# A change to a kernel

A Trainium2 kernel in raw Bass. Each change is traced through the code before it is run; then its result is given, and at the end why.

## The inputs

From the reference program:

~~~python
D_MODEL = 1024
BATCH = 1
SEQ = 512
DEPTH = 2
CHUNK = 64
N_META = 16
ROPE_THETA = 500000.0
ROPE_FRACTION = 4
NORM_EPS = 1e-6
HGRN_HEADS = 4
HGRN_HEAD_DIM = 128
HGRN_WIDTH = HGRN_HEADS * HGRN_HEAD_DIM
ATT_HEADS = 8
ATT_KV_HEADS = 2
ATT_HEAD_DIM = 64
ATT_GROUP = ATT_HEADS // ATT_KV_HEADS
ATT_WIDTH = ATT_HEADS * ATT_HEAD_DIM
ATT_KV_WIDTH = ATT_KV_HEADS * ATT_HEAD_DIM
IDX_HEADS = 8
IDX_HEAD_DIM = 32
TOPK_MAX = 256
Q_BLOCK = 128
N_BRANCHES = 2
N_GROUPS = 4
EXPERTS_PER_GROUP = 8
N_EXPERTS = N_GROUPS * EXPERTS_PER_GROUP
EXPERT_TOP_K = 2
EXPERT_FF = D_MODEL // 4
IN_SPLITS = (HGRN_WIDTH, HGRN_WIDTH, HGRN_WIDTH, HGRN_WIDTH,
             ATT_WIDTH, ATT_KV_WIDTH, ATT_KV_WIDTH,
             IDX_HEADS * IDX_HEAD_DIM, IDX_HEAD_DIM, IDX_HEADS,
             D_MODEL, D_MODEL)
IN_WIDTH = sum(IN_SPLITS)
kernel_name = "hybrid_hgrn2_dsa_hiermoe_streaming"
_drawn_inputs = setup_inputs
def setup_inputs(seed: int = 0) -> dict:
    key = jax.random.key(seed)
    ks = jax.random.split(key, 20)
    f32 = jnp.float32
    nrm = lambda k, shape, s: jax.random.normal(k, shape, f32) * s
    D = D_MODEL
    return {
        "x": nrm(ks[0], (BATCH, SEQ, D), 1.0),
        "meta_tokens": nrm(ks[1], (N_META, D), 1.0),
        "mix_norm_g": 1.0 + nrm(ks[2], (DEPTH, D), 0.02),
        "w_in": nrm(ks[3], (DEPTH, D, IN_WIDTH), D ** -0.5),
        "hgrn_lb_logits": nrm(ks[4], (DEPTH, HGRN_WIDTH), 0.5),
        "hgrn_norm_g": 1.0 + nrm(ks[5], (DEPTH, HGRN_WIDTH), 0.02),
        "idx_k_norm_g": 1.0 + nrm(ks[6], (DEPTH, IDX_HEAD_DIM), 0.02),
        "w_branch_hgrn": nrm(ks[7], (DEPTH, HGRN_WIDTH, D), HGRN_WIDTH ** -0.5),
        "w_branch_dsa": nrm(ks[8], (DEPTH, ATT_WIDTH, D), ATT_WIDTH ** -0.5),
        "w_out": nrm(ks[9], (DEPTH, D, D), D ** -0.5),
        "ffn_norm_g": 1.0 + nrm(ks[10], (DEPTH, D), 0.02),
        "router_group_w": nrm(ks[11], (DEPTH, D, N_GROUPS), D ** -0.5),
        "router_group_b": nrm(ks[12], (DEPTH, N_GROUPS), 0.01),
        "router_expert_w": nrm(ks[13], (DEPTH, D, N_EXPERTS), D ** -0.5),
        "router_expert_b": nrm(ks[14], (DEPTH, N_EXPERTS), 0.01),
        "w_expert_gate": nrm(ks[15], (DEPTH, N_EXPERTS, D, EXPERT_FF), D ** -0.5),
        "w_expert_up": nrm(ks[16], (DEPTH, N_EXPERTS, D, EXPERT_FF), D ** -0.5),
        "w_expert_down": nrm(ks[17], (DEPTH, N_EXPERTS, EXPERT_FF, D), EXPERT_FF ** -0.5),
        "final_norm_g": 1.0 + nrm(ks[18], (D,), 0.02),
    }
def setup_inputs(seed=0):
    import zlib
    import numpy as np
    out = dict(_drawn_inputs(seed))
    spreads = {}
    factors = {}
    for name, (base, spread) in spreads.items():
        noise = np.random.default_rng([zlib.crc32(name.encode()), seed]).standard_normal(out[name].shape)
        drawn = base * np.exp(spread * noise) if base else spread * noise
        out[name] = __import__('jax').numpy.asarray(drawn.astype(out[name].dtype))
    for name, factor in factors.items():
        out[name] = (out[name] * factor).astype(out[name].dtype)
    return out
~~~

## The kernel

This version passes the check below. Parts that the changes do not touch are left out, as marked.

~~~python
from contextlib import ExitStack
import concourse.bass as bass
# ... lines 3 to 8 stand in the diff
ACT = mybir.ActivationFunctionType
AX = mybir.AxisListType.X
P = 128
D = 1024
KC = D // P
SEQ, NMETA = 512, 16
LT = SEQ + NMETA
# ... lines 16 to 26 left out
NE = NG * EPG
FF = D // 4
SLOTS = 64
# ... lines 30 to 36 left out
CHUNKS = ["k3", "k2", "k1", "hi", "hf", "hq", "hg", "ga0", "ga1", "wa", "gb0", "gb1", "wb", "wo0", "wo1", "ro"]
LEVELS = 8
def plan_jobs():
    jobs, last = [], {}
# ... lines 41 to 45 left out
        last[c] = add(*[(c, i) for i in range(NT)])
    add(*[(n, i) for i in range(NT) for n in ("it", "at")])
    for c in ("hf", "hq"):
        last[c] = add(*[(c, j) for j in range(HH)])
# ... lines 50 to 75 left out
    add(("rank",), ("slot",))
    return {j: n for n, j in enumerate(jobs)}, last
# ... lines 78 to 80 left out
DVE_OPS, ACT_OPS = 268, 14
PER = dict(
    pe_done=NJ, dve=DVE_OPS, act=ACT_OPS, ss_ready=0, rms_ready=2, xn_ready=2 * NT, ksq_ready=1,
# ... lines 84 to 98 stand in the diff
def freed_at(job):
    return f"free{JOBS[job] % 4}", JOBS[job] // 4 + 1
PTS = [(i, g, k) for i in range(NT) for g in range(2) for k in range(i + 1)]
PT_COUNT = {b: len([x for x in PTS[:n + 1] if x[2] < x[0]]) for n, b in enumerate(PTS)}
def shape_constants():
    def rope(hd):
        rot = hd // 4
        inv = np.float32(500000.0) ** (-np.arange(0, rot, 2, dtype=np.float32) / np.float32(rot))
        ang = np.arange(LT, dtype=np.float32)[:, None] * inv[None, :]
        out = np.zeros((P, 2, NT, rot // 2), np.float32)
# ... lines 109 to 115 left out
    for l in range(1, LEVELS):
        half = 2 ** (l - 1)
        lv[:, l] = (s // (2 * half) == t // (2 * half)) & (s % (2 * half) < half) & (t % (2 * half) >= half)
    cols = [
        np.eye(P), np.ones((P, P)), (s < t),
        rope(AD), rope(ID),
        np.broadcast_to(np.arange(64.0), (P, 64)), np.broadcast_to(np.arange(NBLK, dtype=float), (P, NBLK)),
        np.broadcast_to(np.arange(NE, dtype=float), (P, NE)),
        np.broadcast_to(np.arange(NG, 0, -1.0), (P, NG)), np.broadcast_to(np.arange(EPG, 0, -1.0), (P, EPG)),
        np.broadcast_to(SLOTS * np.arange(1.0, KMAX + 1), (P, KMAX)),
# ... lines 126 to 139 stand in the diff
        h = sb("resid", [P, NT, D])
        xnT = sb("xnT", [P, KC, LT])
        gu_ring = sb("gu_ring", [P, 2, 4096])
        dn_ring = sb("dn_ring", [P, 2, 2048])
        r1 = sb("r1", [P, 3 * 2560])
        pr = sb("pr", [P, 4224])
        r2 = sb("r2", [P, 3168 + 1584 + 2560])
# ... lines 147 to 149 left out
        ptb = sb("ptb", [P, 2, 1024])
# ... lines 151 to 153 left out
        small = sb("small", [P, 1300])
        qtok = r1[:, 0:NT * 1064].rearrange("p (i n) -> p i n", i=NT)
        hq, hk, hb = (r1[:, n * 2560:(n + 1) * 2560].rearrange("p (h j t) -> p h j t", h=HH, j=NT) for n in range(3))
# ... lines 157 to 165 stand in the diff
        rt = pr[:, 1920:4224]
        ebuf, qe, ke = (pr[:, n * 1280:(n + 1) * 1280].rearrange("p (u t) -> p u t", u=2) for n in range(3))
        osq = pr[:, 0:2560].rearrange("p (h t) -> p h t", h=HH)
        pb = pr[:, :].rearrange("p (h t) -> p h t", h=8)
        sgb = pb
        aqk = r2[:, 0:3168].rearrange("p (c t) -> p c t", c=6)
        ixT = r2[:, 3168:4752].rearrange("p (c t) -> p c t", c=3)
        kwT = r2[:, 3168:4192].rearrange("p (u n) -> p u n", u=2)
# ... lines 174 to 179 stand in the diff
        at_ = [0]
# ... lines 181 to 188 stand in the diff
        def tiny(n):
            at_[0] += n
# ... lines 191 to 243 left out
        def slab(n):
            return ps[:, (n % 4) * 1024:(n % 4 + 1) * 1024]
# ... lines 246 to 259 left out
        def settle(eng):
            eng.sem_inc(sem["settled"], 1)
        @block.sync
        def _(sp):
            sp.dma_start(consts[:, :], a["consts"]).then_inc(sem["const_load"], 16)
            sp.dma_start(dn_ring[:, 0, 0:LEVELS * P], a["level_masks"]).then_inc(sem["const_load"], 16)
            sp.dma_start(lbl[:, :, :].rearrange("p a h -> p (a h)"), a["hgrn_lb_logits"]).then_inc(sem["const_load"], 16)
            for i, r, n, src, s0 in xslices:
                s = a["meta_tokens"] if src == "meta" else a["x"][s0:s0 + n, :]
                sp.dma_start(h[r:r + n, i, :], s).then_inc(sem["x_load"], 16)
            w_in = a["w_in"].rearrange("(l p c) n -> l p c n", l=DEPTH, p=P)
            with sp.Fori(0, DEPTH) as L:
                def at(name, k):
                    return sem[name], L * PER[name] + (START.get(name, 0) + k)
# ... lines 274 to 276 left out
                def load_chunk(n, name):
                    slot = gu_ring[:, n % 2, :]
                    if n >= 2:
                        sp.wait_ge(*at("pe_done", LAST[CHUNKS[n - 2]] + 1))
                    else:
                        sp.wait_ge(*at("g_done", 0))
                    settle(sp)
                    if name in ("wa", "wb"):
                        w = a["w_branch_hgrn" if name == "wa" else "w_branch_dsa"]
                        sp.dma_start(slot.rearrange("p (c n) -> p c n", c=4),
                                     w[bass.ds(L * 512, 512), :].rearrange("(c p) n -> p c n", p=P)).then_inc(
                                         sem[f"gu{n % 2}"], 16)
                    elif name[:2] == "wo":
                        c0 = 512 * int(name[2])
                        sp.dma_start(slot.rearrange("p (c n) -> p c n", c=8),
                                     a["w_out"][bass.ds(L * D, D), c0:c0 + 512].rearrange("(c p) n -> p c n", p=P)).then_inc(
                                         sem[f"gu{n % 2}"], 16)
                    elif name == "ro":
                        sp.dma_start(slot[:, 0:288].rearrange("p (c n) -> p c n", c=8),
                                     a["router_w"][bass.ds(L * D, D), :].rearrange("(p c) n -> p c n", p=P)).then_inc(
                                         sem[f"gu{n % 2}"], 16)
                    else:
                        c0, nn = {"k3": (C_IK, 40), "k2": (C_AK, 512), "k1": (C_AQ, 512), "hi": (C_HI, 512),
                                  "hf": (C_HF, 512), "hq": (C_HQ, 512), "hg": (C_HG, 512), "ga0": (C_GA, 512),
                                  "ga1": (C_GA + 512, 512), "gb0": (C_GB, 512), "gb1": (C_GB + 512, 512)}[name]
# ... lines 302 to 313 stand in the diff
                                     sem[f"dn{u}"], 16)
                for n, name in enumerate(CHUNKS):
                    load_chunk(n, name)
# ... lines 317 to 330 stand in the diff
        def _(pe):
            mm, tr = nc.tensor.matmul, nc.tensor.transpose
            pe.wait_ge(sem["const_load"], 48)
            pe.wait_ge(sem["init"], INITS)
            with pe.Fori(0, DEPTH) as L:
                def at(name, k):
                    return sem[name], L * PER[name] + (START.get(name, 0) + k)
# ... lines 338 to 343 left out
                def chunk(name):
                    n = CHUNKS.index(name)
                    pe.wait_ge(*at(f"gu{n % 2}", 16 * (n // 2 + 1)))
# ... lines 347 to 450 left out
                for hd in range(HH):
# ... lines 452 to 454 left out
                    mm(s[:, 512:640], ones[:, :], osq[:, hd, 512:640], start=True, stop=True).then_inc(sem["pe_done"], 1)
# ... lines 456 to 534 left out
                for n in range(2 * NT):
                    last = mm(s[0:SLOTS, 0:NBLK], Am[0:TS[n % NT], n, :], Bm[0:TS[n % NT], n, :], start=n == 0, stop=n == 2 * NT - 1)
# ... lines 537 to 539 left out
                def transposes(e, u):
                    pe.wait_ge(*at(f"xg{u}", (e - u) * 8 + 16))
                    settle(pe)
# ... lines 543 to 583 stand in the diff
                n_over = pe.value_load(nov[0:1, 0:1], min_val=0, max_val=XBLK)
                with pe.If(n_over > 0):
                    with pe.Fori(0, XBLK) as x:
                        def ov(name, k=1):
                            return sem[name], (L * XBLK + x) * OV[name] + k * OV[name]
                        pe.wait_ge(*ov("ov_x"))
                        settle(pe)
                        for c in range(KC):
                            last = tr(slab(0)[:, c * SLOTS:(c + 1) * SLOTS], xg[0:SLOTS, 0, c:D:KC], ident[0:SLOTS, 0:SLOTS])
                        last.then_inc(sem["ov_t"], 1)
                        pe.wait_ge(*ov("ov_xt"))
                        pe.wait_ge(*ov("ov_w"))
                        w = ovw[:, 0:4096].rearrange("p (m c f) -> p m c f", m=2, c=KC)
                        for m in range(2):
# ... lines 598 to 611 stand in the diff
                    for name in ("ov_t", "ov_g", "ov_d"):
                        pe.sem_inc(sem[name], XBLK)
        @block.vector
        def _(dve):
            V = nc.vector
            tt, ts, stt = V.tensor_tensor, V.tensor_scalar, V.scalar_tensor_tensor
            for r in (r1, r2):
# ... lines 619 to 625 stand in the diff
            dve.wait_ge(sem["init"], INITS)
            V.tensor_copy(sc[:, 0, 4:4 + W[0]], mask0).then_inc(sem["init"], 1)
            V.memset(lb, 0.0).then_inc(sem["init"], 1)
            tt(lb1, lbl[:, 0, :], lbl[:, 1, :], ALU.subtract).then_inc(sem["init"], 1)
# ... lines 630 to 634 left out
            with dve.Fori(0, DEPTH) as L:
                n_ = [0]
                def at(name, k):
                    return sem[name], L * PER[name] + (START.get(name, 0) + k)
# ... lines 639 to 646 left out
                def done(job):
                    dve.wait_ge(*at("pe_done", JOBS[job] + 1))
# ... lines 649 to 652 left out
                def norm_rows(k0):
                    dve.wait_ge(*at("rms_ready", 1 + (k0 > 0)))
                    dve.wait_ge(*at("g_load", 16 * (1 + (k0 > 0))))
# ... lines 656 to 665 left out
                dve.wait_ge(*at("par_load", 48))
                link(ts(llb, lb, 1e-18, None, ALU.max))
                ts(omlb, lb, -1.0, 1.0, ALU.mult, ALU.add).then_inc(sem["lb_ready"], 1)
                link(ts(dec[:, :, 0], lb, 1e-18, NEG, ALU.is_lt, ALU.mult))
                dve.wait_ge(*at("lb_ln", 1))
# ... lines 671 to 716 left out
                def gate_out(j):
# ... lines 718 to 731 left out
                    V.tensor_tensor_scan(flat, reset, flat, 0.0, ALU.mult, ALU.add).then_inc(sem["f_done"], 1)
# ... lines 733 to 751 left out
                def differences(m):
                    hd, l = m // 7, m % 7 + 1
                    half = 2 ** (l - 1)
# ... lines 755 to 760 left out
                    tt(e[:, :, 0, :], mid, b[:, :, 0, :], ALU.subtract).then_inc(sem["d_ready"], 1)
# ... lines 762 to 770 left out
                dve.wait_ge(sem["y_init"], 16 * XBLK * SLOTS // (2 * P))
# ... lines 772 to 779 left out
                for hd in range(HH):
# ... lines 781 to 785 left out
                    tt(ebuf[:, hd % 2, :].rearrange("p (j t) -> p j t", j=NT), b[:, :, P - 1:P].broadcast_to([P, NT, P]), b,
                       ALU.subtract).then_inc(sem["d_ready"], 1)
# ... lines 788 to 861 left out
                for half in range(2):
                    for i in range(NT):
# ... lines 864 to 866 left out
                        tt(o, job_slab(("wo", half, i))[0:n, 0:512], o, ALU.add).then_inc(*free(("wo", half, i)))
# ... lines 868 to 875 left out
                tt(ge, lgg, bc(gmax, 2, NG), ALU.subtract).then_inc(sem["rt_ready"], 1)
# ... lines 877 to 888 left out
                tt(dd, m12[:, 1], m12[:, 0], ALU.subtract).then_inc(sem["rt_ready"], 1)
# ... lines 890 to 926 left out
                tt(Am, bc(io64, 1, 2 * NT), bc(pos, 2, SLOTS), ALU.is_equal)
                link(tt(Bm, bc(ioblk, 1, 2 * NT), bc(blk, 2, NBLK), ALU.is_equal))
                bm4 = Bm.rearrange("p (c i) n -> p c i n", c=2)
                tt(bm4[:, 0], bm4[:, 0], bc(tokid, 2, NBLK), ALU.mult)
                tt(bm4[:, 1], bm4[:, 1], bc(tokid, 2, NBLK), ALU.mult).then_inc(sem["ab_ready"], 1)
                link(tt(xcm, bc(inc, 1, XBLK), bc(ioblk[:, 0:XBLK], 2, NE), ALU.is_le))
                link(V.tensor_reduce(xef, xcm, AX, ALU.add))
                link(ts(xei[0:1, :], xef[0:1, :], float(NE - 1), None, ALU.min))
                V.tensor_copy(nov[0:1, 0:1], inc[0:1, NE - 1:NE]).then_inc(sem["base_ready"], 1)
# ... lines 936 to 955 stand in the diff
                    c, i = k // NT, k % NT
                    n = TS[i]
                    dve.wait_ge(*at(f"yg{k % 2}", 16 * (k // 2 + 1)))
                    if c:
                        dve.wait_ge(*at("cb_done", k - NT + 1))
                    stt(h[0:n, i, :], xg[0:n, k % 2, :], wcomb[0:n, c, i:i + 1], h[0:n, i, :], ALU.mult, ALU.add).then_inc(
                        sem["cb_done"], 1)
                assert n_[0] == PER["dve"], n_[0]
# ... lines 964 to 971 left out
        def _(act):
# ... lines 973 to 978 left out
            with act.Fori(0, DEPTH) as L:
                n_ = [0]
                def at(name, k):
                    return sem[name], L * PER[name] + (START.get(name, 0) + k)
# ... lines 983 to 986 left out
                def done(job):
                    act.wait_ge(*at("pe_done", JOBS[job] + 1))
# ... lines 989 to 992 left out
                def row_rms(weight):
                    act.dma_start(gB, a[weight][bass.ds(L, 1), :].broadcast_to([P, D])).then_inc(sem["g_load"], 16)
# ... lines 995 to 1000 left out
                    A(rms, ss, ACT.Sqrt, scale=1.0 / D, bias=eps_t).then_inc(sem["rms_ready"], 1)
# ... lines 1002 to 1004 left out
                def evacuate(job, key):
                    for i in range(NT):
                        done((key, i))
                        A(xnT[:, :, T0[i]:T0[i] + TS[i]], job_slab((key, i)).rearrange("p (c t) -> p c t", c=KC)[:, :, 0:TS[i]],
                          ACT.Copy).then_inc(*free((key, i)))
                act.wait_ge(*at("cb_done", 0))
                act.dma_start(ik_g, a["idx_k_norm_g"][bass.ds(L, 1), :].broadcast_to([P, ID])).then_inc(sem["par_load"], 16)
                act.dma_start(rb, a["router_b"][bass.ds(L, 1), :].broadcast_to([P, 36])).then_inc(sem["par_load"], 16)
                act.dma_start(hn_g, a["hgrn_norm_g"][bass.ds(L * P, P), :]).then_inc(sem["par_load"], 16)
                row_rms("mix_norm_g")
                evacuate("xt", "xt")
                act.wait_ge(*at("lb_ready", 1))
                A(llb, llb, ACT.Ln).then_inc(sem["lb_ln"], 1)
                for name, c0, n in (("k3", 1024, 40), ("k2", 512, 512), ("k1", 0, 512), ("hi", None, 512)):
# ... lines 1019 to 1024 stand in the diff
                        A(dst, job_slab((name, i))[0:TS[i], 0:n], ACT.Copy).then_inc(*free((name, i)))
                for i in range(NT):
                    done(("it", i))
                    A(ixT[:, :, T0[i]:T0[i] + TS[i]], job_slab(("it", i))[:, 0:384].rearrange("p (c t) -> p c t", c=3)[:, :, 0:TS[i]],
                      ACT.Copy).then_inc(*free(("it", i)))
                    done(("at", i))
                    A(aqk[:, :, T0[i]:T0[i] + TS[i]], job_slab(("at", i))[:, 0:768].rearrange("p (c t) -> p c t", c=6)[:, :, 0:TS[i]],
                      ACT.Copy).then_inc(*free(("at", i)))
# ... lines 1033 to 1039 left out
                for j in range(HH):
# ... lines 1041 to 1044 left out
                    A(d1, o[:, c1], ACT.Copy).then_inc(*free(("hq", j)))
# ... lines 1046 to 1063 left out
                for j in range(NT):
                    n = TS[j]
                    done(("kt", j))
                    A(kwT[0:n, j % 2, :], job_slab(("kt", j))[0:n, 0:512], ACT.Copy).then_inc(*free(("kt", j)))
                    done(("ot", j))
                    A(hq[:, :, j, 0:n], job_slab(("ot", j))[:, 0:512].rearrange("p (h t) -> p h t", h=HH)[:, :, 0:n], ACT.Copy).then_inc(
                        *free(("ot", j)))
                for j in range(HH):
# ... lines 1072 to 1075 left out
                    A(d1, o[:, c1], ACT.Silu).then_inc(*free(("hg", j)))
# ... lines 1077 to 1092 left out
                for n0 in range(2 * NT):
# ... lines 1094 to 1098 left out
                    for k in range(i + 1):
# ... lines 1100 to 1107 left out
                        A(ptq[0:TS[k], m % 4, 0:4 * n], job_slab(("pt", i, g, k))[0:TS[k], 0:4 * n], ACT.Copy).then_inc(*free(("pt", i, g, k)))
                    done(("pv", i, g))
                    A(ybT[:, 2 * g:2 * g + 2, T0[i]:T0[i] + n], job_slab(("pv", i, g))[:, 0:2 * n].rearrange("p (c t) -> p c t", c=2),
                      ACT.Copy).then_inc(*free(("pv", i, g)))
# ... lines 1112 to 1115 left out
                for i in range(NT):
                    act.wait_ge(*at("xn_ready", NT + i + 1))
                    act.dma_start(xrow[T0[i]:T0[i] + TS[i], :], xn[0:TS[i], i % 2, :]).then_inc(sem[f"xw{i % 2}"], 16)
                    done(("xt2", i))
                    A(xnT[:, :, T0[i]:T0[i] + TS[i]], job_slab(("xt2", i)).rearrange("p (c t) -> p c t", c=KC)[:, :, 0:TS[i]],
                      ACT.Copy).then_inc(*free(("xt2", i)))
                act.wait_ge(*at("rt_ready", 1))
# ... lines 1123 to 1161 stand in the diff
                act.wait_ge(*at("base_ready", 1))
                settle(act)
                n_over = act.value_load(nov[0:1, 0:1], min_val=0, max_val=XBLK)
                with act.If(n_over > 0):
                    with act.Fori(0, XBLK) as x:
# ... lines 1167 to 1173 stand in the diff
                        A(ysb[0:SLOTS, 0, :], slab(2)[0:SLOTS, :], ACT.Copy).then_inc(sem["ov_y"], 1)
                        act.wait_ge(*ov("ov_y"))
                        act.dma_start(yrow[bass.ds((x + NE) * SLOTS, SLOTS), :], ysb[0:SLOTS, 0, :]).then_inc(sem["ov_yd"], 16)
                        act.wait_ge(*ov("ov_yd"))
                with act.Else():
                    for name in ("ov_xt", "ov_si", "ov_y", "ov_yd"):
                        act.sem_inc(sem[name], XBLK * OV[name])
                assert n_[0] == PER["act"], n_[0]
            act.wait_ge(sem["cb_done"], DEPTH * PER["cb_done"] + START["cb_done"])
            act.dma_start(gB, a["final_norm_g"].broadcast_to([P, D])).then_inc(sem["fin_g"], 16)
# ... lines 1184 to 1187 left out
            A(rms, ss, ACT.Sqrt, scale=1.0 / D, bias=eps_t).then_inc(sem["fin_rms"], 1)
# ... lines 1189 to 1194 left out
        def _(pool):
            G = nc.gpsimd
            for r in (pr[:, :], ptb[:, :, :], AT[:, :, :, :], vA[:, :, :], S[:, :, :]):
                G.memset(r, 0.0).then_inc(sem["init"], 1)
            pool.wait_ge(sem["init"], INITS - 1)
            G.memset(eps_t, EPS).then_inc(sem["init"], 1)
# ... lines 1201 to 1205 left out
            with pool.Fori(0, DEPTH) as L:
                def at(name, k):
                    return sem[name], L * PER[name] + (START.get(name, 0) + k)
                pool.wait_ge(*at(*freed_at(("hq", HH - 1))))
                for m in range(HH * 7):
                    hd, l, u = m // 7, m % 7 + 1, m % 2
                    half = 2 ** (l - 1)
# ... lines 1213 to 1219 left out
                    G.tensor_tensor(ko[:, :, 0, :], k_[:, :, 0, :], e_[:, :, 0, :], ALU.mult).then_inc(sem["qe_ready"], 1)
                for hd in range(HH):
                    pool.wait_ge(*at(*freed_at(("ot", NT - 1))))
                    q_ = hq[:, hd, :, :].rearrange("p j t -> p (j t)")
                    G.tensor_tensor(osq[:, hd, :], q_, q_, ALU.mult).then_inc(sem["sq_ready"], 1)
                pool.wait_ge(*at("xw0", 48))
                pool.wait_ge(*at("xw1", 32))
                pool.wait_ge(*at(*freed_at(("slot",))))
                settle(pool)
                with pool.Fori(0, NE // 2) as ep:
                    for u in range(2):
                        e = ep * 2 + u
                        pool.wait_ge(*at("t_done", e - 1))
                        G.tensor_copy(stage[:, u:u + 1], idx[:, bass.ds(e, 1)]).then_inc(sem["stg"], 1)
                        pool.wait_ge(*at("stg", e + 1))
                        settle(pool)
                        pool.indirect_dma_start(xg[0:SLOTS, u, :], None, xrow, bass.IndirectOffsetOnAxis(ap=stage[:, u:u + 1], axis=0)).then_inc(
# ... lines 1237 to 1240 left out
                with pool.If(n_over > 0):
                    pool.wait_ge(*at("d_done", NE))
                    settle(pool)
                    with pool.Fori(0, XBLK) as x:
                        def ov(name, k=0):
                            return sem[name], (L * XBLK + x) * OV[name] + OV[name]
                        ex = pool.value_load(xei[0:1, bass.ds(x, 1)], min_val=0, max_val=NE - 1)
                        for m, name in enumerate(("w_expert_gate", "w_expert_up")):
                            pool.dma_start(ovw[:, m * 2048:(m + 1) * 2048],
                                           a[name][bass.ds((L * NE + ex) * D, D), :].rearrange("(p c) f -> p (c f)", p=P)).then_inc(sem["ov_w"], 16)
                        pool.dma_start(ovw[:, 4096:6144].rearrange("p (j n) -> p j n", j=2),
                                       a["w_expert_down"][bass.ds((L * NE + ex) * FF, FF), :].rearrange("(j p) n -> p j n", p=P)).then_inc(
                                           sem["ov_w"], 16)
                        G.tensor_copy(stage[:, 0:1], idx[:, bass.ds(x + NE, 1)]).then_inc(sem["ov_stg"], 1)
                        pool.wait_ge(*ov("ov_stg"))
                        settle(pool)
                        pool.indirect_dma_start(xg[0:SLOTS, 0, :], None, xrow, bass.IndirectOffsetOnAxis(ap=stage[:, 0:1], axis=0)).then_inc(
# ... lines 1258 to 1262 left out
                pool.wait_ge(*at("t_done", NE))
                for u in range(2):
                    pool.wait_ge(*at(f"yd{u}", 8 * NE))
                pool.wait_ge(sem["ov_yd"], L * (16 * XBLK) + 16 * XBLK)
                pool.wait_ge(*at("sidx_ready", 1))
                settle(pool)
                for k in range(2 * NT):
                    if k >= 2:
                        pool.wait_ge(*at("cb_done", k - 1))
                        settle(pool)
# ... lines 1273 to 1278 stand in the diff
    import concourse.bacc as bacc
    from concourse.bass_utils import run_bass_kernel_spmd
    consts, _, lvm = shape_constants()
    arrays = dict(
        consts=consts, level_masks=lvm,
        x=x.reshape(SEQ, D), meta_tokens=meta_tokens, mix_norm_g=mix_norm_g, w_in=w_in.reshape(DEPTH * D, -1),
        hgrn_lb_logits=hgrn_lb_logits.reshape(DEPTH, HH, P).transpose(2, 0, 1).reshape(P, DEPTH * HH),
        hgrn_norm_g=hgrn_norm_g.reshape(DEPTH, HH, P).transpose(0, 2, 1).reshape(DEPTH * P, HH), idx_k_norm_g=idx_k_norm_g,
        w_branch_hgrn=w_branch_hgrn.reshape(-1, D), w_branch_dsa=w_branch_dsa.reshape(-1, D), w_out=w_out.reshape(-1, D),
        ffn_norm_g=ffn_norm_g, router_w=np.concatenate([router_group_w, router_expert_w], -1).reshape(DEPTH * D, NG + NE),
        router_b=np.concatenate([router_group_b, router_expert_b], -1),
        w_expert_gate=w_expert_gate.reshape(-1, FF), w_expert_up=w_expert_up.reshape(-1, FF),
# ... lines 1291 to 1298 left out
~~~

## The check

Each version is built for the chip and then run in the instruction-level simulator with its race detector on. The run must end, and the outputs must be finite and agree with the reference within bounds. A version can fail by a data race, a semaphore race, a deadlock, NaN or inf, wrong values, a read of memory that it has not written, or a refusal by the build. The simulator fills memory that was never written with NaN and refuses most reads of bytes that still belong to an earlier tile. The race detector takes semaphore waits and drains, with what follows from them, as order. Queue order serves between TensorE's matmuls and transposes, except in the row-tile case below; on another engine it does not order a compute instruction's write after an earlier compute instruction's read, whatever the distance. It also counts as data races, when nothing orders them, two engines on one PSUM bank and 32-partition quadrant, reads included; two matmuls from different row tiles of one tiling mode into one bank and quadrant; and two Pool instructions in which different Q7 cores both read or both write the same 16 partitions, the cores being counted from each operand's start partition. A wait on an engine's compute instruction covers its earlier compute instructions. Most reads of SBUF or PSUM bytes last written under another tensor's name are refused, padding included.

## Change 1, to the kernel above

~~~diff
--- before.py
+++ after.py
@@ -3,6 +3,7 @@
 from concourse import mybir
 import numpy as np
 F32 = mybir.dt.float32
+F32R = mybir.dt.float32r
 I32 = mybir.dt.int32
 U8 = mybir.dt.uint8
 ALU = mybir.AluOpType
@@ -84,15 +85,17 @@
     kn_ready=1, rope_ready=1, e_ready=HH, lnf_ready=HH, f_done=HH, rel_used=32, d_ready=32, ex_ready=37, qe_ready=28,
     qb_ready=HH, kw_ready=HH, sq_ready=HH, ya_ready=1, mx_ready=40, p_ready=40, pn_ready=40, pt_used=20, mg_ready=8,
     xw0=48, xw1=32, rt_ready=2, rt_exp=2, c_ready=1, ab_ready=1, idx_ready=1, base_ready=1, sidx_ready=1,
-    g_load=32, par_load=48, lb_ready=1, lb_ln=1, stg=NE, xg0=16 * NE // 2, xg1=16 * NE // 2, t_done=NE, xt_done=NE, g_done=NE,
-    si_done=NE, am_done=NE, d_done=NE, y_done=NE, yd0=16 * NE // 2, yd1=16 * NE // 2, yg0=80, yg1=80, cb_done=10,
+    g_load=32, par_load=48, lb_ready=1, lb_ln=1, stg=NE, xg0=16 * NE // 2, xg1=16 * NE // 2, t_done=NE, xs_hi=NE, xs_done=NE, wg_done=NE, g_done=NE,
+    ge_done=NE, ft_done=NE, si_done=NE, af_done=NE, ah_done=NE, am_done=NE, wh=3 * NE, wl_gate=NE, wl_up=NE, wl_down=NE, d_done=NE, y_done=NE, yd0=16 * NE // 2, yd1=16 * NE // 2, yg0=80, yg1=80, cb_done=10, r1_clear=1,
 )
 for _s in range(4):
     PER[f"free{_s}"] = PER_SLAB[_s]
 for _s in range(2):
-    PER[f"gu{_s}"] = 16 * len(CHUNKS) // 2 + 32 * NE // 2
+    PER[f"gu{_s}"] = 16 * len(CHUNKS) // 2 + 16 * NE // 2
+    PER[f"up{_s}"] = 16 * NE // 2
     PER[f"dn{_s}"] = 16 * NE // 2
-START = {"free0": 1, "free1": 1, "free2": 1, "free3": 1, "t_done": 2, "g_done": 2, "d_done": 2, "y_done": 2, "am_done": 2, "cb_done": 1}
+START = {"free0": 1, "free1": 1, "free2": 1, "free3": 1, "cb_done": 1, "r1_clear": 1,
+         **{n: 2 for n in ("t_done", "xs_done", "wg_done", "g_done", "ge_done", "ft_done", "af_done", "am_done", "d_done", "y_done")}}
 OV = dict(ov_w=48, ov_stg=1, ov_x=16, ov_t=1, ov_xt=1, ov_g=1, ov_si=1, ov_am=1, ov_d=1, ov_y=1, ov_yd=16)
 for _n, _k in OV.items():
     PER[_n] = _k * XBLK
@@ -126,14 +129,19 @@
         np.arange(P)[:, None] + np.array(T0)[None, :],
         np.broadcast_to((np.arange(NT * P) % P != 0), (P, NT * P)),
         np.where((s < NMETA) & (np.arange(W[0])[None] >= NMETA), NEG, 0.0),
+        np.arange(P)[:, None] % SLOTS == np.arange(SLOTS)[None],
     ]
     sizes = [c.shape[1] for c in cols]
     return np.concatenate([np.asarray(c, np.float32) for c in cols], 1), sizes, lv.reshape(P, -1)
 def program(nc, a, out):
     _, sizes, _ = shape_constants()
     with ExitStack() as ctx:
+        start = {}
         def sb(name, shape, dt=F32):
+            start[name] = nc.sbuf_base
             return ctx.enter_context(nc.sbuf_tensor(name, shape, dt))
+        def rounded(name, over, first, n):
+            return nc.alloc_sbuf_tensor_at(name, [P, n], F32R, offset=start[over] + 4 * first)[:, :]
         sem = {n: ctx.enter_context(nc.semaphore(n)) for n in PER}
         for n in ("const_load", "x_load", "init", "lbe", "out_done", "fin_ss", "fin_g", "fin_rms", "fin_y", "settled", "y_init"):
             sem[n] = ctx.enter_context(nc.semaphore(n))
@@ -157,9 +165,11 @@
         sga = r1[:, 2560:2560 + 8 * LT].rearrange("p (c t) -> p c t", c=8)
         xg = r1[:, 0:2048].rearrange("p (u n) -> p u n", u=2)
         ysb = r1[:, 2048:4096].rearrange("p (u n) -> p u n", u=2)
-        xgT = r1[:, 4096:5120].rearrange("p (u c s) -> p u c s", u=2, c=KC)
-        sg = r1[:, 5120:5376].rearrange("p (u n) -> p u n", u=2)
-        am = r1[:, 5376:5632].rearrange("p (u j s) -> p u j s", u=2, j=2)
+        xs = rounded("x_parts", "r1", 4096, 2048).rearrange("p (u c a s) -> p u c a s", u=2, c=KC, a=2)
+        guo = r1[:, 6144:7168].rearrange("p (u n) -> p u n", u=2)
+        ams = rounded("act_parts", "r1", 7168, 512).rearrange("p (u j a s) -> p u j a s", u=2, j=2, a=2)
+        xgT = r1[:, 4096:4608].rearrange("p (c s) -> p c s", c=KC)
+        am = r1[:, 7168:7296].rearrange("p (j s) -> p j s", j=2)
         xn = pr[:, 0:2048].rearrange("p (u n) -> p u n", u=2)
         kdup = pr[:, 0:1280].rearrange("p (i g r d) -> p i g r d", i=NT, g=2, r=2)
         ikdup = pr[:, 1280:1920].rearrange("p (i r d) -> p i r d", i=NT, r=4)
@@ -174,6 +184,11 @@
         vH = r2[:, 4752:7312].rearrange("p (i n) -> p i n", i=NT)
         ybT = r2[:, 4752:4752 + 4 * LT].rearrange("p (c t) -> p c t", c=4)
         ovw = r2[:, 0:6144]
+        sg, amf = (r2[:, 6144 + n * 256:6400 + n * 256].rearrange("p (u n) -> p u n", u=2) for n in range(2))
+        gu_high = [rounded("gate_up_high0", "r2", 0, 4096), rounded("gate_up_high1", "xnT", 0, 4096)]
+        dn_high = [rounded("down_high0", "r2", 4096, 2048), rounded("down_high1", "ptb", 0, 2048)]
+        gu_low = [rounded(f"gate_up_low{u}", "gu_ring", 4096 * u, 4096) for u in range(2)]
+        dn_low = [rounded(f"down_low{u}", "dn_ring", 2048 * u, 2048) for u in range(2)]
         gB = ptb[:, 0, :]
         rel = ptb[:, :, 0:LT]
         ptq = ptb[:, :, :].rearrange("p a (b n) -> p (a b) n", b=2)
@@ -181,8 +196,8 @@
         def const(n):
             at_[0] += sizes[n]
             return consts[:, at_[0] - sizes[n]:at_[0]]
-        ident, ones, tri, rope_a, rope_i, io64, ioblk, ioe, descg, desce, kthr, tokid, reset, mask0 = (
-            const(n) for n in range(14))
+        ident, ones, tri, rope_a, rope_i, io64, ioblk, ioe, descg, desce, kthr, tokid, reset, mask0, fold = (
+            const(n) for n in range(15))
         rope_a = rope_a.rearrange("p (a i d) -> p a i d", a=2, i=NT)
         rope_i = rope_i.rearrange("p (a i d) -> p a i d", a=2, i=NT)
         at_[0] = 0
@@ -302,12 +317,10 @@
                         sp.dma_start(slot[:, 0:8 * nn].rearrange("p (c n) -> p c n", c=8),
                                      a["w_in"][bass.ds(L * D, D), c0:c0 + nn].rearrange("(p c) n -> p c n", p=P)).then_inc(
                                          sem[f"gu{n % 2}"], 16)
-                def load_expert(e, u):
-                    slot = gu_ring[:, u, :]
-                    for m, name in enumerate(("w_expert_gate", "w_expert_up")):
-                        sp.dma_start(slot[:, m * 2048:(m + 1) * 2048],
-                                     a[name][bass.ds((L * NE + e) * D, D), :].rearrange("(p c) f -> p (c f)", p=P)).then_inc(
-                                         sem[f"gu{u}"], 16)
+                def load_expert(e, u, name, m, done):
+                    sp.dma_start(gu_ring[:, u, m * 2048:(m + 1) * 2048],
+                                 a[name][bass.ds((L * NE + e) * D, D), :].rearrange("(p c) f -> p (c f)", p=P)).then_inc(
+                                     sem[done], 16)
                 def load_down(e, u):
                     sp.dma_start(dn_ring[:, u, :].rearrange("p (j n) -> p j n", j=2),
                                  a["w_expert_down"][bass.ds((L * NE + e) * FF, FF), :].rearrange("(j p) n -> p j n", p=P)).then_inc(
@@ -317,14 +330,17 @@
                 settle(sp)
                 for u in range(2):
                     sp.wait_ge(*at("pe_done", LAST[CHUNKS[len(CHUNKS) - 2 + u]] + 1))
-                    load_expert(u, u)
+                    load_expert(u, u, "w_expert_gate", 0, f"gu{u}")
+                    load_expert(u, u, "w_expert_up", 1, f"up{u}")
                     sp.wait_ge(*at("d_done", 0))
                     load_down(u, u)
                 with sp.Fori(1, NE // 2) as ep:
                     for u in range(2):
                         e = ep * 2 + u
+                        sp.wait_ge(*at("wg_done", e - 1))
+                        load_expert(e, u, "w_expert_gate", 0, f"gu{u}")
                         sp.wait_ge(*at("g_done", e - 1))
-                        load_expert(e, u)
+                        load_expert(e, u, "w_expert_up", 1, f"up{u}")
                         sp.wait_ge(*at("d_done", e - 1))
                         load_down(e, u)
         @block.tensor
@@ -543,41 +559,59 @@
                     for c in range(KC):
                         last = tr(slab(0)[:, u * 512 + c * SLOTS:u * 512 + (c + 1) * SLOTS], xg[0:SLOTS, u, c:D:KC], ident[0:SLOTS, 0:SLOTS])
                     last.then_inc(sem["t_done"], 1)
+                def gate_or_up(e, u, m):
+                    pe.wait_ge(*at(("wl_gate", "wl_up")[m], e + 1))
+                    settle(pe)
+                    parts = [w[:, m * 2048:(m + 1) * 2048].rearrange("p (c f) -> p c f", c=KC)
+                             for w in (gu_high[u], gu_low[u])]
+                    o = slab(1)[:, u * 512 + m * FF:u * 512 + (m + 1) * FF]
+                    for c in range(KC):
+                        for w in parts:
+                            last = mm(o, xs[:, u, c, :, :].rearrange("p a s -> p (a s)"), w[:, c, :],
+                                      start=c == 0 and w is parts[0], stop=c == KC - 1 and w is parts[1])
+                    last.then_inc(sem[("wg_done", "g_done")[m]], 1)
                 def gate_up(e, u):
-                    pe.wait_ge(*at("xt_done", e + 1))
-                    pe.wait_ge(*at(f"gu{u}", 16 * len(CHUNKS) // 2 + (e - u) * 16 + 32))
-                    w = gu_ring[:, u, :].rearrange("p (m c f) -> p m c f", m=2, c=KC)
-                    for m in range(2):
-                        for j in range(2):
-                            o = slab(1)[:, u * 512 + (2 * m + j) * SLOTS:u * 512 + (2 * m + j + 1) * SLOTS]
-                            for c in range(KC):
-                                last = mm(o, w[:, m, c, j * P:(j + 1) * P], xgT[:, u, c, :], start=c == 0, stop=c == KC - 1)
-                    last.then_inc(sem["g_done"], 1)
+                    pe.wait_ge(*at("xs_done", e + 1))
+                    pe.wait_ge(*at("ge_done", e - 1))
+                    gate_or_up(e, u, 0)
+                    gate_or_up(e, u, 1)
+                def fold_transposed(e, u):
+                    pe.wait_ge(*at("ge_done", e + 1))
+                    pe.wait_ge(*at("af_done", e - 1))
+                    settle(pe)
+                    for j in range(4):
+                        last = mm(slab(3)[:, u * 512 + j * SLOTS:u * 512 + (j + 1) * SLOTS], guo[:, u, j * P:(j + 1) * P],
+                                  fold, start=True, stop=True)
+                    last.then_inc(sem["ft_done"], 1)
                 def down(e, u):
                     pe.wait_ge(*at("am_done", e + 1))
-                    pe.wait_ge(*at(f"dn{u}", (e - u) * 8 + 16))
+                    pe.wait_ge(*at("wl_down", e + 1))
+                    pe.wait_ge(*at("y_done", e))
                     settle(pe)
-                    w = dn_ring[:, u, :].rearrange("p (j n) -> p j n", j=2)
+                    high, low = (w.rearrange("p (j n) -> p j n", j=2) for w in (dn_high[u], dn_low[u]))
                     for half in range(2):
+                        cols = slice(half * 512, (half + 1) * 512)
                         for j in range(2):
-                            last = mm(slab(2 + u)[0:SLOTS, half * 512:(half + 1) * 512], am[:, u, j, :],
-                                      w[:, j, half * 512:(half + 1) * 512], start=j == 0, stop=j == 1)
+                            for n, (part, w) in enumerate(((0, high), (0, low), (1, high))):
+                                last = mm(slab(2)[0:SLOTS, cols], ams[:, u, j, part, :], w[:, j, cols],
+                                          start=j == 0 and n == 0, stop=j == 1 and n == 2)
                     last.then_inc(sem["d_done"], 1)
+                def expert(e, u, first=False, last=False):
+                    gate_up(e, u)
+                    if not last:
+                        pe.wait_ge(*at("xs_done", e))
+                        transposes(e + 1, 1 - u)
+                    if not first:
+                        down(e - 1, 1 - u)
+                    fold_transposed(e, u)
                 transposes(0, 0)
-                transposes(1, 1)
-                gate_up(0, 0)
-                gate_up(1, 1)
-                down(0, 0)
-                with pe.Fori(1, NE // 2) as ep:
+                expert(0, 0, first=True)
+                expert(1, 1)
+                with pe.Fori(1, NE // 2 - 1) as ep:
                     for u in range(2):
-                        e = ep * 2 + u
-                        pe.wait_ge(*at("xt_done", e - 1))
-                        transposes(e, u)
-                        pe.wait_ge(*at("am_done", e - 1))
-                        gate_up(e, u)
-                        pe.wait_ge(*at("y_done", e - 2))
-                        down(e - 1, 1 - u)
-                pe.wait_ge(*at("y_done", NE - 2))
+                        expert(ep * 2 + u, u)
+                expert(NE - 2, 0)
+                expert(NE - 1, 1, last=True)
                 down(NE - 1, 1)
                 pe.wait_ge(*at("base_ready", 1))
                 settle(pe)
@@ -598,14 +632,14 @@
                             for j in range(2):
                                 o = slab(1)[:, (2 * m + j) * SLOTS:(2 * m + j + 1) * SLOTS]
                                 for c in range(KC):
-                                    last = mm(o, w[:, m, c, j * P:(j + 1) * P], xgT[:, 0, c, :], start=c == 0, stop=c == KC - 1)
+                                    last = mm(o, w[:, m, c, j * P:(j + 1) * P], xgT[:, c, :], start=c == 0, stop=c == KC - 1)
                         last.then_inc(sem["ov_g"], 1)
                         pe.wait_ge(*ov("ov_am"))
                         settle(pe)
                         w = ovw[:, 4096:6144].rearrange("p (j n) -> p j n", j=2)
                         for half in range(2):
                             for j in range(2):
-                                last = mm(slab(2)[0:SLOTS, half * 512:(half + 1) * 512], am[:, 0, j, :],
+                                last = mm(slab(2)[0:SLOTS, half * 512:(half + 1) * 512], am[:, j, :],
                                           w[:, j, half * 512:(half + 1) * 512], start=j == 0, stop=j == 1)
                         last.then_inc(sem["ov_d"], 1)
                 with pe.Else():
@@ -619,7 +653,7 @@
                 V.memset(r[:, :], 0.0).then_inc(sem["init"], 1)
             V.memset(small[:, :], 1.0).then_inc(sem["init"], 1)
             V.memset(sc[:, :, :], 0.0).then_inc(sem["init"], 1)
-            for name in ("free0", "free1", "free2", "free3", "t_done", "g_done", "d_done", "y_done", "am_done", "cb_done"):
+            for name in START:
                 dve.sem_inc(sem[name], START[name])
             dve.wait_ge(sem["const_load"], 48)
             V.tensor_copy(lvm[:, :, :].rearrange("p l t -> p (l t)"), dn_ring[:, 0, 0:LEVELS * P]).then_inc(sem["init"], 1)
@@ -936,20 +970,48 @@
                 done(("slot",))
                 V.tensor_copy(idx[:, :], job_slab(("slot",))[0:SLOTS, 0:NBLK]).then_inc(*free(("slot",)))
                 V.tensor_copy(lb, lb1)
-                with dve.Fori(0, NE // 2) as ep:
+                def weight_low(e, u, part):
+                    n = ("gate", "up", "down").index(part)
+                    dve.wait_ge(*at("wh", 3 * e + n + 1))
+                    w, high, low = ((dn_ring[:, u, :], dn_high[u], dn_low[u]) if n == 2 else
+                                    (x[:, n * 2048:(n + 1) * 2048] for x in (gu_ring[:, u, :], gu_high[u], gu_low[u])))
+                    tt(low, w, high.bitcast(F32), ALU.subtract).then_inc(sem["wl_" + part], 1)
+                def rows_low(e, u):
+                    dve.wait_ge(*at("xs_hi", e + 1))
+                    tt(xs[:, u, :, 1, :], slab(0)[:, u * 512:(u + 1) * 512].rearrange("p (c s) -> p c s", c=KC),
+                       xs[:, u, :, 0, :].bitcast(F32), ALU.subtract).then_inc(sem["xs_done"], 1)
+                def product(e, u):
+                    dve.wait_ge(*at("si_done", e + 1))
+                    tt(amf[:, u, :], slab(3)[:, u * 512 + 128:u * 512 + 256], sg[:, u, :], ALU.mult).then_inc(sem["af_done"], 1)
+                    dve.wait_ge(*at("af_done", e + 1))
+                    dve.wait_ge(*at("d_done", e - 1))
+                    x = amf[:, u, :].rearrange("p (j s) -> p j s", j=2)
+                    V.tensor_copy(ams[:, u, :, 0, :], x).then_inc(sem["ah_done"], 1)
+                    dve.wait_ge(*at("ah_done", e + 1))
+                    tt(ams[:, u, :, 1, :], x, ams[:, u, :, 0, :].bitcast(F32), ALU.subtract).then_inc(sem["am_done"], 1)
+                def expert(e, u, last=False):
+                    if not last:
+                        weight_low(e + 1, 1 - u, "gate")
+                        weight_low(e + 1, 1 - u, "up")
+                        rows_low(e + 1, 1 - u)
+                    product(e, u)
+                    if not last:
+                        weight_low(e + 1, 1 - u, "down")
+                for part in ("gate", "up", "down"):
+                    weight_low(0, 0, part)
+                rows_low(0, 0)
+                with dve.Fori(0, NE // 2 - 1) as ep:
                     for u in range(2):
-                        e = ep * 2 + u
-                        dve.wait_ge(*at("si_done", e + 1))
-                        dve.wait_ge(*at("d_done", e - 1))
-                        tt(am[:, u, :, :].rearrange("p j s -> p (j s)"), slab(1)[:, u * 512 + 128:u * 512 + 256], sg[:, u, :], ALU.mult).then_inc(
-                            sem["am_done"], 1)
+                        expert(ep * 2 + u, u)
+                expert(NE - 2, 0)
+                expert(NE - 1, 1, last=True)
                 dve.wait_ge(*at("base_ready", 1))
                 settle(dve)
                 n_over = dve.value_load(nov[0:1, 0:1], min_val=0, max_val=XBLK)
                 with dve.If(n_over > 0):
                     with dve.Fori(0, XBLK) as x:
                         dve.wait_ge(sem["ov_si"], L * XBLK + x + 1)
-                        tt(am[:, 0, :, :].rearrange("p j s -> p (j s)"), slab(1)[:, 128:256], sg[:, 0, :], ALU.mult).then_inc(sem["ov_am"], 1)
+                        tt(am.rearrange("p j s -> p (j s)"), slab(1)[:, 128:256], sg[:, 0, :], ALU.mult).then_inc(sem["ov_am"], 1)
                 with dve.Else():
                     dve.sem_inc(sem["ov_am"], XBLK)
                 for k in range(2 * NT):
@@ -1019,6 +1081,8 @@
                     if name == "hi":
                         act.wait_ge(*at("ksq_ready", 1))
                         A(krms, kss, ACT.Sqrt, scale=1.0 / ID, bias=eps_t).then_inc(sem["kn_ready"], 1)
+                    if name == "k3":
+                        act.wait_ge(*at("r1_clear", 0))
                     for i in range(NT):
                         done((name, i))
                         dst = vH[0:TS[i], i, :] if name == "hi" else qtok[0:TS[i], i, c0:c0 + n]
@@ -1123,39 +1187,66 @@
                 A(ge, ge, ACT.Exp).then_inc(sem["rt_exp"], 1)
                 act.wait_ge(*at("rt_ready", 2))
                 A(ed, dd, ACT.Exp).then_inc(sem["rt_exp"], 1)
-                def rows_in(e, u):
+                def weight_high(e, u, part):
+                    if part == "gate":
+                        act.wait_ge(*at(f"gu{u}", 16 * len(CHUNKS) // 2 + (e - u) * 8 + 16))
+                        act.wait_ge(*at("wg_done", e - 1))
+                        w, high = gu_ring[:, u, 0:2048], gu_high[u][:, 0:2048]
+                    elif part == "up":
+                        act.wait_ge(*at(f"up{u}", (e - u) * 8 + 16))
+                        act.wait_ge(*at("g_done", e - 1))
+                        w, high = gu_ring[:, u, 2048:4096], gu_high[u][:, 2048:4096]
+                    else:
+                        act.wait_ge(*at(f"dn{u}", (e - u) * 8 + 16))
+                        act.wait_ge(*at("d_done", e - 1))
+                        w, high = dn_ring[:, u, :], dn_high[u]
+                    A(high, w, ACT.Copy).then_inc(sem["wh"], 1)
+                def rows_high(e, u):
                     act.wait_ge(*at("t_done", e + 1))
                     act.wait_ge(*at("g_done", e - 1))
-                    A(xgT[:, u, :, :].rearrange("p c s -> p (c s)"), slab(0)[:, u * 512:(u + 1) * 512], ACT.Copy).then_inc(sem["xt_done"], 1)
-                def gate(e, u):
+                    A(xs[:, u, :, 0, :], slab(0)[:, u * 512:(u + 1) * 512].rearrange("p (c s) -> p c s", c=KC),
+                      ACT.Copy).then_inc(sem["xs_hi"], 1)
+                def gate_up_out(e, u):
                     act.wait_ge(*at("g_done", e + 1))
-                    act.wait_ge(*at("am_done", e - 1))
-                    A(sg[:, u, :], slab(1)[:, u * 512:u * 512 + 128], ACT.Silu).then_inc(sem["si_done"], 1)
+                    act.wait_ge(*at("ft_done", e - 1))
+                    A(guo[:, u, :], slab(1)[:, u * 512:(u + 1) * 512], ACT.Copy).then_inc(sem["ge_done"], 1)
+                def silu(e, u):
+                    act.wait_ge(*at("ft_done", e + 1))
+                    act.wait_ge(*at("af_done", e - 1))
+                    A(sg[:, u, :], slab(3)[:, u * 512:u * 512 + 128], ACT.Silu).then_inc(sem["si_done"], 1)
                 def rows_out(e, u, first=False):
                     act.wait_ge(*at("d_done", e + 1))
                     if not first:
                         act.wait_ge(*at(f"yd{u}", (e - u) * 8))
-                    A(ysb[0:SLOTS, u, :], slab(2 + u)[0:SLOTS, :], ACT.Copy).then_inc(sem["y_done"], 1)
+                    A(ysb[0:SLOTS, u, :], slab(2)[0:SLOTS, :], ACT.Copy).then_inc(sem["y_done"], 1)
                     act.wait_ge(*at("y_done", e + 1))
                     act.dma_start(yrow[bass.ds(e * SLOTS, SLOTS), :] if not isinstance(e, int) else yrow[e * SLOTS:(e + 1) * SLOTS, :],
                                   ysb[0:SLOTS, u, :]).then_inc(sem[f"yd{u}"], 16)
-                rows_in(0, 0)
-                rows_in(1, 1)
-                gate(0, 0)
-                gate(1, 1)
-                rows_out(0, 0, first=True)
-                rows_in(2, 0)
-                gate(2, 0)
-                rows_out(1, 1, first=True)
-                rows_in(3, 1)
-                gate(3, 1)
-                rows_out(2, 0)
-                with act.Fori(2, NE // 2) as ep:
+                def expert(e, u, first=False, last=False):
+                    if not last:
+                        weight_high(e + 1, 1 - u, "gate")
+                        weight_high(e + 1, 1 - u, "up")
+                    gate_up_out(e, u)
+                    if not last:
+                        rows_high(e + 1, 1 - u)
+                    if not first:
+                        rows_out(e - 1, 1 - u, first=isinstance(e, int) and e <= 2)
+                    silu(e, u)
+                    if not last:
+                        weight_high(e + 1, 1 - u, "down")
+                for part in ("gate", "up", "down"):
+                    weight_high(0, 0, part)
+                rows_high(0, 0)
+                done(("slot",))
+                expert(0, 0, first=True)
+                expert(1, 1)
+                expert(2, 0)
+                expert(3, 1)
+                with act.Fori(2, NE // 2 - 1) as ep:
                     for u in range(2):
-                        e = ep * 2 + u
-                        rows_in(e, u)
-                        gate(e, u)
-                        rows_out(e - 1, 1 - u)
+                        expert(ep * 2 + u, u)
+                expert(NE - 2, 0)
+                expert(NE - 1, 1, last=True)
                 rows_out(NE - 1, 1)
                 for u in range(2):
                     act.wait_ge(*at(f"yd{u}", 8 * NE))
@@ -1167,7 +1258,7 @@
                         def ov(name):
                             return sem[name], (L * XBLK + x) * OV[name] + OV[name]
                         act.wait_ge(*ov("ov_t"))
-                        A(xgT[:, 0, :, :].rearrange("p c s -> p (c s)"), slab(0)[:, 0:512], ACT.Copy).then_inc(sem["ov_xt"], 1)
+                        A(xgT.rearrange("p c s -> p (c s)"), slab(0)[:, 0:512], ACT.Copy).then_inc(sem["ov_xt"], 1)
                         act.wait_ge(*ov("ov_g"))
                         A(sg[:, 0, :], slab(1)[:, 0:128], ACT.Silu).then_inc(sem["ov_si"], 1)
                         act.wait_ge(*ov("ov_d"))
@@ -1273,6 +1364,7 @@
                     n = TS[k % NT]
                     pool.indirect_dma_start(xg[0:n, k % 2, :], None, yrow, bass.IndirectOffsetOnAxis(ap=sidx[0:n, k:k + 1], axis=0)).then_inc(
                         sem[f"yg{k % 2}"], 16)
+                G.memset(r1[:, 4096:], 0.0).then_inc(sem["r1_clear"], 1)
 def kernel(x, meta_tokens, mix_norm_g, w_in, hgrn_lb_logits, hgrn_norm_g, idx_k_norm_g, w_branch_hgrn,
            w_branch_dsa, w_out, ffn_norm_g, router_group_w, router_group_b, router_expert_w, router_expert_b,
            w_expert_gate, w_expert_up, w_expert_down, final_norm_g):
~~~

### Trace

1. The hunks, in order.
- `F32R` is added.
- `PER` gains `xs_hi`, `xs_done`, `wg_done`, `ge_done`, `ft_done`, `af_done`, `ah_done`, `wh`, `wl_*`, `up0/1`, `r1_clear`; `gu` shrinks; `START` grows.
- Constant `fold`, [128, 64].
- `rounded` places float32r tensors under new names at the addresses of existing ones.
- `xs`, `guo`, `ams`, `xgT`, `am` in `r1[4096:7680]`.
- `sg`, `amf` move to `r2[6144:6656]`; `gu_high`, `dn_high` lie over `r2`, `xnT`, `ptb`; `gu_low`, `dn_low` over the rings.
- SP loads gate and up separately.
- PE: split matmuls into slab 1, fold into slab 3, down into slab 2.
- Overflow path: new `xgT`, `am` views.
- DVE: `START` loop, `weight_low`, `rows_low`, `product`.
- ACT: `r1_clear` wait, `weight_high`, `rows_high`, `gate_up_out`, `silu`.
- Pool: memset of `r1[:, 4096:]` at the end of a layer.

2. Layout in `r1` (7680 words): `xs` 4096..6144, `guo` 6144..7168, `ams` 7168..7680, disjoint. `gu_high[1]` takes 4096 of the 8 x 528 = 4224 words of `xnT`; `dn_high[1]` takes all 2048 of `ptb`. SBUF grows only by the 64 columns of `fold`.

3. Operands. Gate/up: stationary [128, 128] and moving [128, 256], both float32r, output 256 columns in bank 2+u. Fold: fp32 both sides, 64 columns, banks 6 and 7. Down: 512 columns, 64 partitions, banks 4 and 5. `rows_low` and `product` each take one PSUM input. The float32r tensors are written by ACT and DVE, not by an SP DMA. Whether the builder accepts these float32r outputs, the Trainium skill does not say.

4. Semaphore convention: `at(n, k)` is `L*PER + START + k`, met once k increments of the layer have come. `gu{u}`: 128 from chunks plus 16 x 16 = 384. ACT waits 128+16 for e=0, 128+256 for e=30 and 31: equal to the total. `wh`: three per expert in the order gate, up, down; DVE waits `3e+n+1`, 96 for down of e=31. With `START` 2, k = -1 gives a non-negative value.

5. Deadlock? Prologue: ACT `weight_high(0)` x3, `rows_high(0)` needs `t_done` 1 from `transposes(0,0)`. DVE answers with `wl_*` 1 and `xs_done` 1; `gate_up(0)` runs. Trip e=5: PE `gate_up(5)` needs `xs_done` 6, from DVE `rows_low(5)` in expert(4), after ACT `rows_high(5)` in expert(4) and `transposes(5)` in PE expert(4). `down(4)` needs `wl_down` 5 (DVE expert(3)) and `y_done` 4 (ACT expert(4), needing `d_done` 4). ACT `weight_high(6,"down")` needs `dn0` for expert 6, which SP issues after `d_done` 5, given by `down(4)`. Last: `down(31)` needs `y_done` 31 from `rows_out(30)` in ACT expert(31). No cycle forms.

6. PSUM. Slab 1 bank u: `ge_done e-1` holds PE until expert e-2 is copied out. Slab 3 bank u: `af_done e-1` follows both Silu and product of e-2; product waits `si_done e+1`, so ACT and DVE do not meet on the bank. Slab 0: `xs_hi e+1` separates ACT from DVE, `xs_done e` holds the next transposes. Slab 2: `y_done e`. In slab 1 the gate group ends before the `start` of the up group, so cleared bits harm nothing.

7. First write to `r2` and `xnT` aliases. ACT has waited `rt_ready` 2, which follows the router logits and thus all earlier matmuls on `r2` and `xnT`. `dn_high[1]` over `ptb`: its first write, in ACT's `expert(0, 0)`, stands behind `done(("slot",))`, which also follows DVE's `norm_rows` reads of `gB`. `xs` over `sga`/`hk`: `rows_high(0)` waits `t_done` 1, after slot job. These close on printed waits, with the router lines left out.

8. Ring in place. `tt(low, w, high...)` reads the ring name after the DMA (`wh` follows the `gu` wait) and writes the low name; PE reads the low name after `wl_*`. SP rewrites gate of slot u after `wg_done e-1`, up after `g_done e-1`. Next layer's chunks wait `g_done` 0 and write before reading. Every ring read is preceded by a write under its name.

9. Names in the next layer. Experts leave `r2[0:6144]` under `gate_up_high0` and `down_high0`, `xnT[0:4096]` under `gate_up_high1`, `ptb` under `down_high1`. Does a later read by the old name find unrewritten bytes?
- `xnT`: `evacuate` writes T0[i]..T0[i]+TS[i] of all 8 chunks; 528 columns, fully rewritten.
- `aqk`, `ixT`, `ybT`: written over 528 columns, all partitions.
- `gB`: the DMA rewrites 1024 words on all partitions, also before the final norm.
- `vH` (4752..7312), `kwT`, `ptq`: written on `0:TS` partitions only. Their readers (PE lines 347 to 534, and the writers of `rel`) are left out; whether they read past `TS` cannot be settled.
- `r1[4096:]`: restored by the new memset.

10. The memset's order against earlier accesses. Pool has waited `t_done NE`, `yd{u}` 8*NE = 256, `ov_yd`, and `cb_done` up to 8. `yd` full follows `rows_out(31)`, thus `d_done` 32, thus all PE reads of `xs`, `guo`, `ams` and DVE's `am_done` 32; ACT writes are covered through ACT's `y_done` wait. The overflow path is covered by `ov_yd`. The gathers in flight write `xg`, 0..2048, outside the range. `sidx`, `wcomb` are not defined in `r1` on printed lines. Backward order holds.

11. The memset's order against the next layer. `r1_clear`: START 1, PER 1; at L=0 the wait is 1, met by the start value; at L=1 it is 2, met only after the memset. ACT waits before its k3 writes to `qtok` (0..5320). DVE's accesses of `qtok` and `hk`, `hb` follow projections evacuated by ACT after that wait, by the visible chain `ksq_ready`, `kn_ready`. At the last layer the increment brings it to 3 with no waiter; the final-norm lines are mostly left out. Whether the final stage uses `r1[4096:]` is unseen.

12. Semaphore races. `up{u}`, `gu{u}`, `dn{u}` each have one DMA in flight in the loop. At the prologue gate u follows `pe_done` of the last chunk in slot u. `wh` has one source after the start. `y_done`: ACT waits its own increment, as before.

13. Same-engine neighbours. `amf[u]` rewritten at e+2 after DVE's reads at e: DVE waits `d_done e+1`? That wait stands after the write, so it gives no cover. The cover is `si_done e+3`, after `ft_done e+3`; fold(e+2) is queued behind `down(e+1)`, which waited `am_done e+2`. Ordered. `sg[u]`: `af_done e-1`. `guo[u]`: `ft_done e-1`. `xs` high write: `g_done e-1` follows the PE reads and DVE's `xs_done`. `high` rewrite: `wg_done e-1` follows `wl_gate`, covering DVE's read.

14. Overflow path. `ovw` loads wait `d_done NE`, after all reads of the `r2` aliases; `xgT` and `am` are written under `r1` before their reads. The PE transposes into slab 0 follow `ov_x`, hence `d_done NE`. `down` into slab 2 follows ACT's `rows_out(31)` through `ov_xt`.

15. Values. Output partition a*64+s holds part a of slot s times (high+low). `fold[p, s] = p%64 == s` sums both parts and transposes: blocks j=0,1 gate, j=2,3 up. Silu reads 0:128, product 128:256, matching `ams[j]` and down rows `(j p)`. Down drops only low x low. The result agrees.

16. Weighing. No printed line gives a certain race, deadlock or wrong value. The open risks, in order: a build refusal of the float32r operands or aliases, then a read in layer 1 of padding in `r2` or `ptb` left under the new names, decided by omitted lines. The riskiest visible access is the memset of `r1[:, 4096:]`, closed by `act.wait_ge(*at("r1_clear", 0))` and the `yd` waits. The forecast is a pass, with moderate confidence.

Verdict before the run: it passes the check (chance of passing: 57 in 100).

### Result

The version passed the check.

## Why change 1 passed

A near version read memory that it had not written, or went out of bounds:

~~~text
RuntimeError: Attempt to read data for sbuf tensor r1 (id: 10) accessed memory that's potentially conflicting with
  - x_parts_49 (line 144, 
~~~

From that version to this one:

~~~diff
--- before.py
+++ after.py
@@ -87,5 +87,5 @@
     xw0=48, xw1=32, rt_ready=2, rt_exp=2, c_ready=1, ab_ready=1, idx_ready=1, base_ready=1, sidx_ready=1,
     g_load=32, par_load=48, lb_ready=1, lb_ln=1, stg=NE, xg0=16 * NE // 2, xg1=16 * NE // 2, t_done=NE, xs_hi=NE, xs_done=NE, wg_done=NE, g_done=NE,
-    ge_done=NE, ft_done=NE, si_done=NE, af_done=NE, ah_done=NE, am_done=NE, wh=3 * NE, wl_gate=NE, wl_up=NE, wl_down=NE, d_done=NE, y_done=NE, yd0=16 * NE // 2, yd1=16 * NE // 2, yg0=80, yg1=80, cb_done=10,
+    ge_done=NE, ft_done=NE, si_done=NE, af_done=NE, ah_done=NE, am_done=NE, wh=3 * NE, wl_gate=NE, wl_up=NE, wl_down=NE, d_done=NE, y_done=NE, yd0=16 * NE // 2, yd1=16 * NE // 2, yg0=80, yg1=80, cb_done=10, r1_clear=1,
 )
 for _s in range(4):
@@ -95,5 +95,5 @@
     PER[f"up{_s}"] = 16 * NE // 2
     PER[f"dn{_s}"] = 16 * NE // 2
-START = {"free0": 1, "free1": 1, "free2": 1, "free3": 1, "cb_done": 1,
+START = {"free0": 1, "free1": 1, "free2": 1, "free3": 1, "cb_done": 1, "r1_clear": 1,
          **{n: 2 for n in ("t_done", "xs_done", "wg_done", "g_done", "ge_done", "ft_done", "af_done", "am_done", "d_done", "y_done")}}
 OV = dict(ov_w=48, ov_stg=1, ov_x=16, ov_t=1, ov_xt=1, ov_g=1, ov_si=1, ov_am=1, ov_d=1, ov_y=1, ov_yd=16)
@@ -1082,4 +1082,6 @@
                         act.wait_ge(*at("ksq_ready", 1))
                         A(krms, kss, ACT.Sqrt, scale=1.0 / ID, bias=eps_t).then_inc(sem["kn_ready"], 1)
+                    if name == "k3":
+                        act.wait_ge(*at("r1_clear", 0))
                     for i in range(NT):
                         done((name, i))
@@ -1363,4 +1365,5 @@
                     pool.indirect_dma_start(xg[0:n, k % 2, :], None, yrow, bass.IndirectOffsetOnAxis(ap=sidx[0:n, k:k + 1], axis=0)).then_inc(
                         sem[f"yg{k % 2}"], 16)
+                G.memset(r1[:, 4096:], 0.0).then_inc(sem["r1_clear"], 1)
 def kernel(x, meta_tokens, mix_norm_g, w_in, hgrn_lb_logits, hgrn_norm_g, idx_k_norm_g, w_branch_hgrn,
            w_branch_dsa, w_out, ffn_norm_g, router_group_w, router_group_b, router_expert_w, router_expert_b,
~~~

The weak place is `xs = rounded("x_parts", "r1", 4096, 2048)`. The expert loop leaves words 4096..6144 of `r1` last written under `x_parts`, and 7168..7680 under `act_parts`. The next layer uses those words under `r1`: `qtok` (0..5320), `hk` (2560..5120), `hb` (5120..7680). Its printed writes do not cover all of them, and the writers of `hk` and `hb` are left out. ACT's copies write `qtok` on `0:TS[i]` partitions only, and each head of `hk` and `hb` spans 640 columns for 528 tokens.

The deciding rule is the check's, echoed by the message: most reads of SBUF or PSUM bytes last written under another name are refused, padding included. The near version lacks `G.memset(r1[:, 4096:], 0.0)` and was refused on a read of `r1` conflicting with `x_parts_49`. The reader is not named; it is likely a second-layer read of such padding. Before the change the expert buffers were views of `r1`, so the name never changed.

The memset rewrites 4096..7680 under `r1`. The waits on `yd{u}` (256 per layer) and `ov_yd` place it after the expert accesses. `act.wait_ge(*at("r1_clear", 0))`, value 2 at L=1, holds the `k3` copies until the memset is complete. Whether the leftover values would matter on a chip: not run.

The trace in hindsight. Step 9 decided it with "`r1[4096:]`: restored by the new memset", and steps 10 and 11 closed both orderings. Step 9 never showed which read needs the memset, and step 16 ranked padding in `r2` and `ptb` second among the open risks, after a build refusal, whereas the near version failed on `r1`.

Steps 7 and 9 rested on left-out router, `vH`, `kwT`, `ptq` and `rel` lines and on the unprinted `T0`, `TS`. The "visible chain" of step 11 leaves DVE's first wait on `qtok` unprinted.

The result settles, for the build and simulator only, that the float32r operands and aliases are accepted and that no checked read of `r1`, `r2` or `ptb` meets another name.

To carry over. When a change lays a newly named tensor over an existing buffer inside a layer loop, list the next trip's reads under the old name, padding rows and columns included. Check that a write under the old name covers them, ordered by waits on both sides.
